# A change to a kernel

A Trainium2 kernel in raw Bass. Each change is traced through the code before it is run; then its result is given, and at the end why.

## The inputs

From the reference program:

~~~python
D_MODEL = 1024
BATCH = 1
SEQ = 1024
DEPTH = 1
MEM_LEN = 256
EPS = 1e-6
NEG = -1e30
MAX_POS_OFFSET = 4096
MLA_HEADS = 4
MLA_NOPE = 64
MLA_ROPE = 32
MLA_V = 64
MLA_Q_RANK = 192
MLA_KV_RANK = 128
MLA_OUT = MLA_HEADS * MLA_V
ROPE_THETA = 10000.0
LRU_WIDTH = 512
LRU_BLOCKS = 8
LRU_BLOCK = LRU_WIDTH // LRU_BLOCKS
CONV_W = 4
LRU_C = 8.0
DIFF_HEADS = 4
DIFF_DK = 32
DIFF_DV = 2 * DIFF_DK
DIFF_QK = DIFF_HEADS * 2 * DIFF_DK
DIFF_OUT = DIFF_HEADS * DIFF_DV
MIX_WIDTH = MLA_OUT + LRU_WIDTH + DIFF_OUT
IN_SPLITS = (
    MLA_Q_RANK,
    MLA_Q_RANK + MLA_KV_RANK,
    MLA_Q_RANK + MLA_KV_RANK + MLA_ROPE,
    MLA_Q_RANK + MLA_KV_RANK + MLA_ROPE + LRU_WIDTH,
    MLA_Q_RANK + MLA_KV_RANK + MLA_ROPE + 2 * LRU_WIDTH,
    MLA_Q_RANK + MLA_KV_RANK + MLA_ROPE + 2 * LRU_WIDTH + DIFF_QK,
    MLA_Q_RANK + MLA_KV_RANK + MLA_ROPE + 2 * LRU_WIDTH + 2 * DIFF_QK,
)
N_BUCKETS = 32
MAX_DIST = 128
CROSS_HEADS = 4
CROSS_DH = D_MODEL // CROSS_HEADS
~~~

The reference program's inputs, by name, type and shape:

~~~text
x: float32 [1, 1024, 1024]
mem: float32 [1, 256, 1024]
positions: int32 [1, 1024]
rel_bias: float32 [32, 4]
norm_mix: float32 [1, 1024]
w_in: float32 [1, 1024, 2144]
mla_q_norm: float32 [1, 192]
mla_w_uq: float32 [1, 192, 384]
mla_kv_norm: float32 [1, 128]
mla_w_ukv: float32 [1, 128, 512]
lru_conv_w: float32 [1, 4, 512]
lru_conv_b: float32 [1, 512]
lru_w_a: float32 [1, 8, 64, 64]
lru_b_a: float32 [1, 8, 64]
lru_w_x: float32 [1, 8, 64, 64]
lru_b_x: float32 [1, 8, 64]
lru_lambda: float32 [1, 512]
diff_lambda: float32 [1, 4, 32]
diff_norm: float32 [1, 64]
out_norm_mla: float32 [1, 256]
out_norm_lru: float32 [1, 512]
w_out: float32 [1, 1024, 1024]
norm_cross: float32 [1, 1024]
norm_mem: float32 [1, 1024]
w_cq: float32 [1, 1024, 1024]
w_ckv: float32 [1, 1024, 2048]
w_co: float32 [1, 1024, 1024]
norm_ffn: float32 [1, 1024]
peer_w_q: float32 [1, 1024, 1024]
peer_keys: float32 [1, 2, 128, 64]
peer_u: float32 [1, 16384, 1024]
peer_v: float32 [1, 16384, 1024]
norm_final: float32 [1024]
~~~

## The kernel

This version passes the check below. Parts that the changes do not touch are left out, as marked.

~~~python
import math
from contextlib import ExitStack
import concourse.bass as bass
import numpy as np
from concourse import mybir
F32 = mybir.dt.float32
I32 = mybir.dt.int32
U32 = mybir.dt.uint32
ALU = mybir.AluOpType
ACT = mybir.ActivationFunctionType
AX_X = mybir.AxisListType.X
P = 128
D = 1024
KT = D // P
SEQ = 1024
NB = SEQ // P
MEM = 256
# ... lines 18 to 20 left out
MLA_H, NOPE, ROPE, MLA_V = 4, 64, 32, 64
Q_RANK, KV_RANK = 192, 128
MLA_SCALE = 1.0 / math.sqrt(NOPE + ROPE)
ROPE_THETA = 10000.0
LRU_W, LRU_G, CONV_W = 512, 64, 4
# ... lines 26 to 32 left out
HEADS, NKEYS, TOPK = 8, 128, 16
EXPERTS = HEADS * TOPK
HALF = 512
W_RING = 7
G_RING = 8
STEP = 8
STEPS = EXPERTS // STEP
# ... lines 40 to 45 left out
_COLS = [("mix", KT), ("cross", KT), ("mem", KT), ("ffn", KT), ("qn", 2), ("kvn", 1), ("yn", KT), ("conv_w", CONV_W * LT),
         ("conv_b", LT), ("gate_b", 2 * LT), ("lam", LT), ("freq", 1), ("sign", 1)]
COL, N_COLS = {}, 0
# ... lines 49 to 60 left out
ROUND = 1.5 * 2.0 ** 23
PIECES = [("norm_mix", 1.5), ("project_0", 3.9), ("project_1", 5.9), ("project_2", 4.2), ("latents", 0.9),
          ("project_3", 4.2), ("project_4", 2.4), ("mla_up", 1.5), ("conv", 0.8), ("gates", 2.8), ("recur", 2.1),
# ... lines 64 to 70 stand in the diff
def sum_index(j):
    return j - j // SHARE
def spans():
    total, done, out = sum(n for _, n in PIECES), 0, []
    for name, n in PIECES:
# ... lines 76 to 86 stand in the diff
SUM_SLOTS = G_RING - G_RING // SHARE
FIRST = EXPERTS // 2
EARLY = G_RING
END = EXPERTS + SUM_LAG
def program(nc, x, wstream, columns, w_uq, w_ukv, w_gates, keys_t, ffn_gain, final_gain, mem, positions, pos_cols,
            rel_bias, diff_lambda, peer_u, peer_v, out):
    with ExitStack() as ctx:
# ... lines 94 to 101 left out
        w_ring = sb("w_ring", [P, W_RING, HALF])
        ident = sb("ident", [P, P])
# ... lines 104 to 116 left out
        x_next = sb("x_next", [P, D])
        x_cur = sb("x_cur", [P, D])
        h_cur = sb("h_cur", [P, D])
        xs = sb("xs", [P, D])
        hT = sb("hT", [P, KT, P])
        e0 = sb("e0", [P, D])
        e1 = sb("e1", [P, D])
        pT = sb("pT", [P, KT, P])
        bias_t = sb("bias_t", [P, 2, SEQ])
        x_in = bias_t[:, 1, :]
        feat_a = sb("feat_a", [P, KT * P])
# ... lines 128 to 132 left out
        small = sb("small", [P, 128])
# ... lines 134 to 173 left out
        ahead = rows[:, 13, :]
# ... lines 175 to 184 left out
        ps_t = [pb("ps_t0", 512), pb("ps_t1", 512)]
# ... lines 186 to 191 left out
        w_landed = [sem(f"w_landed{i}") for i in range(W_RING)]
# ... lines 193 to 205 left out
        handed = sem("handed")
        squared, scaled, turned, hT_made = sem("squared"), sem("scaled"), sem("turned"), sem("hT_made")
# ... lines 208 to 221 left out
        k_ps, k_out = sem("key_ps"), sem("key_out")
        g_arg, g_exp = sem("g_arg"), sem("g_exp")
        x_copied, gain_landed = sem("x_copied"), sem("gain_landed")
        x_handed, ids_handed, v_ids_handed = sem("x_handed"), sem("ids_handed"), sem("v_ids_handed")
# ... lines 226 to 230 left out
        fin_sum, fin_sq, fin_made, fin_stored = sem("fin_sum"), sem("fin_sq"), sem("fin_made"), sem("fin_stored")
        class Steps:
            def __init__(self, semaphore):
                self.sem, self.origin, self.n = semaphore, 0, 0
            def start(self, origin):
                self.origin, self.n = origin, 0
# ... lines 237 to 241 left out
            def run(self, eng, ins):
                self.note(ins)
                self.settle(eng)
        def ge(eng, semaphore, value):
            if isinstance(value, int) and value <= 0:
                return
            eng.wait_ge(semaphore, value)
# ... lines 249 to 252 left out
        def place(b, i):
            if isinstance(b, int) and b == 0 and i < IN_SLICES:
                return i
            return b * BLOCK_SLICES + (MEM_SLICES + i)
        def products(b, i):
            return i if isinstance(b, int) and b == 0 and i <= IN_SLICES else b * BLOCK_SLICES + (MEM_SLICES + i)
        def slot_of(n):
            return (n - MEM_SLICES) % W_RING
# ... lines 261 to 269 stand in the diff
                if self.bp is not None:
                    for p in range(self.at, r):
                        self.position(self.bp, p)
                elif self.opening is not None:
                    for p in range(self.at, r):
                        self.opening(p)
                self.at = max(self.at, r)
            def part(self, share):
                self.to(int(self.first + share * (self.last - self.first)))
# ... lines 279 to 284 stand in the diff
        def counter(eng, name):
# ... lines 286 to 294 stand in the diff
        block = ctx.enter_context(nc.Block())
        @block.sync
        def _(sp):
            def load_w(i, n):
                slot = slot_of(n) if isinstance(n, int) else (i - MEM_SLICES) % W_RING
                ge(sp, w_used, n - W_RING + 1)
                sp.dma_start(w_ring[:, slot, :], wstream[i]).then_inc(w_landed[slot], 16)
            sp.dma_start(cols[:, :], columns).then_inc(cols_in, 16)
            sp.dma_start(x_in[:, :], x[0:P, :]).then_inc(x_landed, 16)
            sp.dma_start(table[:, :], rel_bias.partition_broadcast(P)).then_inc(rows_in, 16)
            sp.dma_start(g_cur[:, 0:4 * DK], diff_lambda.partition_broadcast(P)).then_inc(rows_in, 16)
            for i in range(W_RING):
# ... lines 307 to 330 left out
            def store_rows():
# ... lines 332 to 337 left out
                with sp.Else():
                    for reg, value in ((row_at, P), (col_at, 0), (row_step, P), (col_step, 0)):
                        sp.reg_mov(reg, value)
                    with sp.Fori(0, NB) as b:
# ... lines 342 to 344 left out
                            sp.dma_start(bias_rows[h, bass.ds(b * P + P, P), 0:SEQ], rows[:, h, :]).then_inc(pre["stored"], 16)
                    sp.wait_ge(pre["stored"], 16 * (NB + 1) * (DIFF_H + 1))
# ... lines 347 to 353 stand in the diff
                at, left = sp.snap(row_at, min_val=0, max_val=SEQ), sp.snap(col_at, min_val=0, max_val=SEQ)
                sp.wait_ge(ones_made, 1)
                if turn == 1:
                    sp.wait_ge(x_copied, b + 1)
                else:
                    ge(sp, bias_used, b * (DIFF_H + 1) + max(turn - 1, 0))
                sp.dma_start(bias_t[:, turn % 2, :], bias_rows[h, bass.ds(at, P), bass.ds(left, SEQ)]).then_inc(bias_landed[turn % 2], 16)
                if h == DIFF_H - 1:
# ... lines 362 to 369 stand in the diff
            def load_rope(b):
                sp.wait_ge(ones_made, 1)
                ge(sp, q_rope, b)
                ge(sp, k_rope, b)
                sp.dma_start(rope_t[NOPE:NOPE + ROPE, :, :],
                             rope_d[:, :, bass.ds(b * P, P)].rearrange("c r t -> r c t")).then_inc(rope_landed, 16)
            per_tile = 2
            w_at = {"project_0": (0, 3), "project_1": (3, 7), "project_2": (7, 11), "project_3": (11, 15),
                    "project_4": (15, 17), "mix_out": (17, 25), "cross_q": (25, 33), "cross_out": (33, 41),
# ... lines 379 to 393 stand in the diff
                    store_rows()
                    load_bias(b, DIFF_H)
                    load_bias(b, 0)
# ... lines 397 to 403 stand in the diff
                    load_w(i, IN_SLICES + i)
                elif MEM_SLICES <= i < MEM_SLICES + W_RING:
# ... lines 406 to 412 stand in the diff
                sp.wait_ge(ones_made, 1)
                sp.wait_ge(ids_handed, 2 * b + 2)
                sp.dma_start(e1[:, :], final_gain.partition_broadcast(P)).then_inc(gain_landed, 16)
# ... lines 416 to 423 stand in the diff
        def _(pool):
            pool.memset(ident[:, :], 0.0).then_inc(pool_step, 1)
# ... lines 426 to 428 left out
            pool.affine_select(out=ident[:, :], in_=ident[:, :], compare_op=ALU.not_equal, fill=1.0, base=0,
# ... lines 430 to 486 left out
            with pool.Else():
# ... lines 488 to 501 left out
                pool.wait_ge(pre["steps"], 1)
                pool.wait_ge(pre["curve_ps"], 1)
                pool.iota(ahead.bitcast(I32), [[1, SEQ]], base=0, channel_multiplier=-1).then_inc(ahead_made, 1)
                pool.wait_ge(ahead_made, 1)
                pool.tensor_copy(ahead, ahead.bitcast(I32)).then_inc(ahead_made, 1)
# ... lines 507 to 540 left out
        def _(pe):
# ... lines 542 to 545 left out
            def block_slice(b, i):
# ... lines 547 to 552 left out
                pe.wait_ge(w_landed[slot], 16 * (BLOCK_SLICES // W_RING) * b + 16 * (ahead_of + i // W_RING + 1))
# ... lines 554 to 559 left out
            def turn_mem():
                for t in range(MT):
                    pe.wait_ge(pre["xs"], t + 1)
                    for k in range(KT):
                        ins = pe.transpose((ps_sum, ps_s)[t][:, k * P:(k + 1) * P], mem_x[t][:, k * P:(k + 1) * P], ident[:, :])
                    ins.then_inc(pre["turned"], 1)
            def mem_piece(i):
                if i == 0:
                    pe.wait_ge(pre["memT"], 2 * MT)
                if i < 2 * KT:
# ... lines 570 to 573 left out
                    at = (f // 2) % 2 * HALF + (f % 2) * MEM
                    for k in range(4):
                        kt = 4 * half + k
                        ins = pe.matmul(ps_sum[:, at:at + MEM], w[:, k, :], mem_t[:, kt, :], start=(kt == 0), stop=(kt == KT - 1))
# ... lines 578 to 586 left out
            def opening(p):
                if MEM_AT <= p < MEM_AT + MEM_SLICES:
                    mem_piece(p - MEM_AT)
# ... lines 590 to 598 stand in the diff
                    w = block_slice(b, 2 * i + half).rearrange("p (k c) -> p k c", k=4)
                    for k in range(4):
                        kt = 4 * half + k
                        ins = pe.matmul(dst, w[:, k, :], hT[:, kt, :], start=(kt == 0), stop=(kt == KT - 1))
                    ins.then_inc(w_used, 1)
            def project(b, g, first, n):
                if g == 0:
                    pe.wait_ge(hT_made, 6 * b + 2)
                if g >= 2:
                    pe.wait_ge(proj_out[g - 2], b + 1)
                for i in range(n):
                    pace.part(i / n)
                    dst = ps_p[g % 2][:, i * P:(i + 1) * P]
                    if g < 4:
                        col_tile(b, first + i, dst)
                    else:
                        for half in range(2):
                            w = block_slice(b, 2 * (first + i) + half).rearrange("p (k c) -> p k c", k=4)
                            for k in range(4):
                                kt = 4 * half + k
                                ins = pe.matmul(dst, hT[:, kt, :], w[:, k, :], start=(kt == 0), stop=(kt == KT - 1))
                            ins.then_inc(w_used, 1)
            def latents(b):
                pe.wait_ge(lat_sq, b + 1)
                sq = pT
                pe.matmul(ps_t[0][:, 0:P], ones[:, :], sq[:, 0, :], start=True, stop=False)
                pe.matmul(ps_t[0][:, 0:P], ones[0:64, :], sq[0:64, 1, :], start=False, stop=True)
                pe.matmul(ps_t[0][:, P:2 * P], ones[:, :], sq[:, 2, :], start=True, stop=True).then_inc(lat_sum, 1)
            def mla_up(b):
# ... lines 628 to 639 left out
                pe.matmul(ps_t[1][:, 0:MLA_H * MLA_V], latent_n[:, 2, :], wukv[:, 1, :], start=True, stop=True).then_inc(up_v, 1)
            def gates(b):
# ... lines 642 to 720 left out
            def mix_out(b):
# ... lines 722 to 755 left out
            def peer_scores(b):
                pe.wait_ge(q_out, 4 * b + 4)
                for g in range(2):
# ... lines 759 to 764 left out
                    ins.then_inc(k_ps, 1)
            front = {
                "norm_mix": lambda b: turn_x(b, 0), "latents": latents, "mla_up": mla_up, "gates": gates, "recur": recur,
                "join": join, "mix_out": mix_out, "norm_cross": lambda b: turn_x(b, 1),
                "cross_q": lambda b: queries(b, 0, 25), "cross_scores": cross_scores, "cross_mix": cross_mix,
                "cross_out": cross_out, "norm_ffn": lambda b: turn_x(b, 2), "peer_q": lambda b: queries(b, 1, 41),
                "peer_scores": peer_scores,
# ... lines 772 to 777 stand in the diff
            def add_row(bp, p):
                j = p - SUM_LAG
                if j >= 0 and not on_vector(j):
                    n = sum_index(j)
                    pe.wait_ge(diag_made, bp * SUM_ROWS + n + 1)
                    pe.wait_ge(v_landed[j % G_RING], bp * (16 * EXPERTS // G_RING) + 16 * (j // G_RING + 1))
                    if j == 0:
                        ge(pe, fin_sum, bp)
# ... lines 786 to 792 left out
            def first_project():
                project(0, 0, 0, 3)
                curves()
            def second_project():
                project(0, 1, 3, 4)
                turn_mem()
            def first_up():
                pe.wait_ge(consts_in, 80)
                pe.wait_ge(pre["curve"], DIFF_H)
                mla_up(0)
# ... lines 803 to 815 stand in the diff
        @block.scalar
        def _(act):
            def copy(dst, src, scale=1.0):
                return act.activation(dst, src, ACT.Copy, scale=scale)
# ... lines 820 to 829 stand in the diff
                    if t:
                        act.wait_ge(pre["square"], t)
                    act.activation(pT[:, :, :].rearrange("p a b -> p (a b)"), mem_x[t][:, :], ACT.Square,
                                   accum_out=small[:, 122 + t:123 + t]).then_inc(pre["square"], 1)
            def out_curves():
                act.wait_ge(pre["curve_ps"], 1)
                for h in range(DIFF_H):
                    copy(curve[h][:, 0:near], bc(ps_t[1][:, h * P:h * P + 1], [P, near]))
                    copy(curve[h][:, near:SEQ], ps_t[1][:, h * P:(h + 1) * P]).then_inc(pre["curve"], 1)
            def early_exps():
                act.wait_ge(pre["abs"], 1)
                act.activation(small[:, 12:12 + LT], small[:, 8:8 + LT], ACT.Exp, scale=-1.0).then_inc(pre["exp"], 1)
                act.wait_ge(pre["lamsum"], 1)
                act.activation(lam_t[:, 2:4], lam_t[:, 0:2], ACT.Exp).then_inc(pre["lamexp"], 1)
            def spread_angles():
                act.wait_ge(cols_in, 16)
                at, own = slice(COL["freq"], COL["freq"] + 2), slice(NOPE, NOPE + ROPE)
                for a in (0, 1, 3):
                    copy(cols[a * ROPE:(a + 1) * ROPE, at], cols[own, at]).then_inc(pre["spread"], 1)
# ... lines 849 to 857 left out
            def opening(p):
# ... lines 859 to 869 left out
            def project_0(b):
                pace.part(1)
                act.wait_ge(w_used, products(b, 6))
                copy(latent.rearrange("p a t -> p (a t)"), ps_p[0][:, 0:3 * P])
                copy(k_swap[NOPE:NOPE + ROPE, :], ps_p[0][96:128, P:2 * P]).then_inc(proj_out[0], 1)
            def project_1(b):
                pace.part(1)
                act.wait_ge(w_used, products(b, 14))
                copy(q_diff.rearrange("p a t -> p (a t)"), ps_p[1][:, 0:2 * P], DIFF_SCALE)
                copy(k_diff[:, :, bass.ds(b * P, P)], ps_p[1][:, 2 * P:4 * P].rearrange("p (a t) -> p a t", a=2)).then_inc(proj_out[1], 1)
            def project_2(b):
                pace.part(1)
                act.wait_ge(w_used, products(b, 22))
                copy(conv_in[:, :, CONV_W - 1:], ps_p[0][:, :].rearrange("p (a t) -> p a t", a=LT)).then_inc(proj_out[2], 1)
# ... lines 884 to 889 stand in the diff
                act.wait_ge(w_used, products(b, 34))
                copy(v_diff[:, bass.ds(b, 1), :].rearrange("p a c -> p (a c)"), ps_p[0][:, 0:2 * P]).then_inc(proj_out[4], 1)
            def mla_up(b):
                act.wait_ge(up_q, b + 1)
                copy(e1[NOPE:NOPE + ROPE, 0:512], ps_p[1][96:128, :]).then_inc(q_swap, 1)
# ... lines 895 to 898 left out
                copy(v_mla[:, bass.ds(b, 1), :].rearrange("p a c -> p (a c)"), ps_t[1][:, 0:MLA_H * MLA_V]).then_inc(kv_out, 1)
            def gates(b):
                pace.part(0.1)
                act.wait_ge(q_rope, b + 1)
                for a, dst in ((0, lru_t), (1, lru_i)):
                    act.wait_ge(gate_ps, 2 * b + a + 1)
                    for i in range(LT):
                        ins = act.activation(dst[:, i, :], ps_t[a][:, i * P:(i + 1) * P], ACT.Tanh,
# ... lines 907 to 918 left out
            def exp_scores(b, n, buf):
                act.wait_ge(s_max, 12 * b + n + 1)
                keys_n = key_tiles(b) * P
                act.activation(buf[:, 0:keys_n], buf[:, 0:keys_n], ACT.Exp, bias=small[:, 32 + n:33 + n],
                               accum_out=small[:, 48 + n:49 + n]).then_inc(s_exp, 1)
            def out_pT(b, m):
                n = key_tiles(b) // 2
                for g in range(2):
                    act.wait_ge(p_turned, 16 * b + (2 * m + g + 1))
                    copy(pT[:, n * g:n * g + n, :].rearrange("p a t -> p (a t)"), ps_t[g][:, 0:n * P]).then_inc(pT_made, 1)
# ... lines 929 to 939 left out
            def queries(b, n):
                for g in range(2):
                    pace.part((g + 1) / 2)
                    act.wait_ge(w_used, products(b, (50, 82)[n] + 8 * (g + 1)))
                    copy(feat_a[:, g * 512:(g + 1) * 512], ps_p[g][:, :], CROSS_SCALE if n == 0 else 1.0).then_inc(q_out, 1)
            def cross_scores(b):
                act.wait_ge(c_max, b + 1)
                for h in range(CROSS_H):
                    ins = act.activation(e0[:, h * MEM:(h + 1) * MEM], ps_s[:, h * MEM:(h + 1) * MEM], ACT.Exp,
                                         bias=small[:, 64 + h:65 + h], accum_out=small[:, 68 + h:69 + h])
                ins.then_inc(c_exp, 1)
            def cross_mix(b):
                pace.part(0.6)
                for g in range(2):
                    act.wait_ge(c_turned, 2 * b + g + 1)
                    copy(pT[:, 4 * g:4 * g + 4, :].rearrange("p a t -> p (a t)"), ps_t[g][:, :]).then_inc(c_pT, 1)
# ... lines 956 to 959 left out
            def peer_scores(b):
                for g in range(2):
                    act.wait_ge(k_ps, 2 * b + g + 1)
                    copy((e0, e1)[g][:, :], ps_s[:, :]).then_inc(k_out, 1)
# ... lines 964 to 967 left out
            front = {
                "norm_mix": lambda b: square_x(b, 0), "project_0": project_0, "project_1": project_1, "project_2": project_2,
                "project_3": project_3, "project_4": project_4, "mla_up": mla_up, "gates": gates,
# ... lines 971 to 976 stand in the diff
                front[f"diff_{h}"] = lambda b, h=h: diff(b, h)
            def position(bp, p):
                if p % STEP == STEP - 1 and p < EXPERTS:
                    s = p // STEP
                    act.wait_ge(u_used, bp * EXPERTS + (G_RING + (s + 1) * STEP))
                    act.activation(acts[:, s * STEP:(s + 1) * STEP], dots[:, s * STEP:(s + 1) * STEP], ACT.Gelu).then_inc(acts_made, 1)
                j = p - DIAG_LAG
                if 0 <= j < EXPERTS and not on_vector(j):
                    n = sum_index(j)
                    if j % STEP == 0:
                        act.wait_ge(coef_made, bp * STEPS + (j // STEP + 1))
                    act.wait_ge(v_used, bp * SUM_ROWS + (n + SUM_SLOTS - 3))
                    act.activation(diag[:, n % 4, :], ident[:, :], ACT.Copy, scale=coef[:, j:j + 1]).then_inc(diag_made, 1)
            def finish(bp):
                act.wait_ge(fin_sum, bp + 1)
                act.activation(e0[:, :], x_cur[:, :], ACT.Square, accum_out=out_stat[:, 0:1]).then_inc(fin_sq, 1)
                act.wait_ge(ones_made, 1)
                act.wait_ge(fin_made, bp + 1)
                act.dma_start(out[bass.ds(bp * P, P), :], x_cur[:, :]).then_inc(fin_stored, 16)
            def first_norm():
                square_x(0, 0)
                spread_angles()
                square_mem()
            def first_project():
                project_0(0)
                out_curves()
            def second_project():
                project_1(0)
                rope_sines()
# ... lines 1006 to 1018 stand in the diff
            pace.to(END)
            finish(NB - 1)
        @block.vector
        def _(dve):
            steps = Steps(dve_step)
            scores_waited, keys_waited, top_waited = (counter(dve, n) for n in ("scores_waited", "keys_waited", "top_waited"))
            def run(ins):
                steps.run(dve, ins)
            def rsqrt(y, v, t, step=run):
                step(dve.tensor_scalar(t.bitcast(I32), v.bitcast(I32), 1, None, ALU.logical_shift_right))
                step(dve.tensor_scalar(y.bitcast(I32), t.bitcast(I32), -1.0, float(0x5F3759DF), ALU.mult, ALU.add))
                for _ in range(3):
                    step(dve.scalar_tensor_tensor(t, y, -0.5, y, ALU.mult, ALU.mult))
                    step(dve.tensor_tensor(t, t, v, ALU.mult))
                    step(dve.scalar_tensor_tensor(y, t, 1.5, y, ALU.add, ALU.mult))
            prep = Steps(prep_step)
            lam4, neg4, e4, s4, q4, r4 = (small[:, 8 + LT * i:8 + LT * (i + 1)] for i in (0, 2, 1, 3, 4, 5))
# ... lines 1036 to 1044 left out
            def buckets():
# ... lines 1046 to 1056 left out
                for h in range(DIFF_H):
                    dve.tensor_scalar(on_diag[:, h, :], ident[:, :], by_away[:, h:h + 1], None, ALU.mult).then_inc(pre["on_diag"], 1)
            def scale_mem():
                for t in range(MT):
# ... lines 1061 to 1063 left out
                    dve.tensor_scalar(mem_x[t][:, :], mem_x[t][:, :], small[:, 125:126], None, ALU.mult).then_inc(pre["xs"], 1)
                    dve.wait_ge(pre["xs"], t + 1)
# ... lines 1066 to 1072 left out
            def positions_read():
# ... lines 1074 to 1097 left out
                prepare(dve.tensor_copy(flag[:, :], small[:, 127:128]))
                dve.nop().then_inc(pre["flag"], 1)
            def lambdas():
                dl, out_scratch = g_cur[:, 0:4 * DK], e1
# ... lines 1102 to 1106 left out
                dve.tensor_tensor(steps_t[:, :], table[:, DIFF_H:], table[:, 0:(BUCKETS - 1) * DIFF_H], ALU.subtract)\
                   .then_inc(pre["steps"], 1)
                dve.wait_ge(pre["lamsum"], 1)
            def decays():
# ... lines 1111 to 1121 left out
                prepare(dve.tensor_scalar(lru_c[:, 0:LT], r4, -4.0, None, ALU.mult))
                prepare(dve.tensor_scalar(lru_c[:, LT:2 * LT], r4, 4.0, None, ALU.mult))
                dve.wait_ge(pre["lamexp"], 1)
# ... lines 1125 to 1142 stand in the diff
                    dve.tensor_tensor(hT[:, 4 * g:4 * g + 4, :], ps_t[g][:, :].rearrange("p (a t) -> p a t", a=4),
                                      bc(col(gain, 4 * g, 4).unsqueeze(2), [P, 4, P]), ALU.mult).then_inc(hT_made, 1)
            def latents(b):
                dve.wait_ge(proj_out[0], b + 1)
                dve.tensor_tensor(pT[:, 0:3, :], latent, latent, ALU.mult).then_inc(lat_sq, 1)
                pace.part(0.7)
                dve.wait_ge(lat_sum, b + 1)
                steps.note(dve.tensor_scalar(pT[:, 3, :], ps_t[0][:, 0:P], 1.0 / Q_RANK, EPS, ALU.mult, ALU.add))
                run(dve.tensor_scalar(pT[:, 4, :], ps_t[0][:, P:2 * P], 1.0 / KV_RANK, EPS, ALU.mult, ALU.add))
                flat = pT[:, :, :].rearrange("p a t -> p (a t)")
                rsqrt(flat[:, 5 * P:7 * P], flat[:, 3 * P:5 * P], flat[:, 0:2 * P])
                dve.scalar_tensor_tensor(latent_n[:, 0, :], latent[:, 0, :], col("qn", 0), pT[:, 5, :], ALU.mult, ALU.mult)
                dve.scalar_tensor_tensor(latent_n[0:64, 1, :], latent[0:64, 1, :], col("qn", 1)[0:64, :], pT[0:64, 5, :],
                                         ALU.mult, ALU.mult)
                dve.scalar_tensor_tensor(latent_n[:, 2, :], latent[:, 2, :], col("kvn"), pT[:, 6, :], ALU.mult, ALU.mult)\
                   .then_inc(lat_n, 1)
            def mla_up(b):
                rr = slice(NOPE, NOPE + ROPE)
                dve.wait_ge(rope_landed, 16 * b + 16)
                steps.note(dve.tensor_tensor(pT[rr, 3, :], latent[rr, 1, :], rope_t[rr, 0, :], ALU.mult))
# ... lines 1163 to 1166 left out
                straight = e1[rr, 512:1024].rearrange("p (a t) -> p a t", a=MLA_H)
                swapped = e1[rr, 0:512].rearrange("p (a t) -> p a t", a=MLA_H)
# ... lines 1169 to 1174 left out
            def conv(b):
# ... lines 1176 to 1185 left out
            def gates(b):
# ... lines 1187 to 1213 left out
            def masked_max(b, n, buf, bias):
# ... lines 1215 to 1218 left out
                dve.tensor_scalar(small[:, 32 + n:33 + n], small[:, 16 + n:17 + n], -1.0, None, ALU.mult).then_inc(s_max, 1)
# ... lines 1220 to 1246 left out
            def join(b):
# ... lines 1248 to 1262 left out
                dve.tensor_tensor(o, o, bc(small[:, 96:100].unsqueeze(2), [P, DIFF_H, DV]), ALU.mult).then_inc(y_made, 1)
# ... lines 1264 to 1269 left out
            def add_out(b, first):
                for n in range(2):
                    pace.part((n + 1) / 2)
                    dve.wait_ge(w_used, products(b, first + KT * (n + 1)))
                    dve.tensor_tensor(x_next[:, n * 512:(n + 1) * 512], x_next[:, n * 512:(n + 1) * 512],
                                      ps_s[:, n * 512:(n + 1) * 512], ALU.add).then_inc(out_added, 1)
            def cross_scores(b):
                dve.wait_ge(c_ps, b + 1)
                run(dve.tensor_reduce(small[:, 60:64], ps_s[:, :].rearrange("p (h m) -> p h m", h=CROSS_H), AX_X, ALU.max))
                dve.tensor_scalar(small[:, 64:68], small[:, 60:64], -1.0, None, ALU.mult).then_inc(c_max, 1)
# ... lines 1280 to 1287 left out
            def top16(values, indices, sources, share0, share1):
                n = len(sources)
                for first in (0, 8):
# ... lines 1291 to 1293 left out
                    for v, s in zip(values, sources):
                        dve.max(v[:, first:first + 8], s).then_inc(top_step, 1)
                    part(1)
                    wait_more(dve, top_step, top_waited, n)
                    for v, i, s in zip(values, indices, sources):
                        dve.max_index(i[:, first:first + 8], v[:, first:first + 8], s).then_inc(top_step, 1)
                        if first == 0:
                            dve.match_replace(s, v[:, 0:8], s, -3.0e38).then_inc(top_step, 1)
                    wait_more(dve, top_step, top_waited, 2 * n if first == 0 else n)
            def top(b, g):
                pace.part(0.2)
                wait_more(dve, k_out, keys_waited, 1)
                at = range(8 * g, 8 * g + 8)
                top16([top_v[:, a, :] for a in at], [top_i[:, a, :] for a in at],
                      [(e0, e1)[g][:, k * NKEYS:(k + 1) * NKEYS] for k in range(8)], 0.2, 1.0)
            def choose(b, g):
# ... lines 1310 to 1326 left out
                steps.note(dve.tensor_scalar(pick_i[:, 0, c4], flat_i, 4, None, ALU.logical_shift_right))
# ... lines 1328 to 1344 left out
                run(dve.tensor_reduce(small[:, 106:106 + HEADS], g3, AX_X, ALU.add))
                run(dve.reciprocal(small[:, 114:114 + HEADS], small[:, 106:106 + HEADS]))
                run(dve.tensor_tensor(g3, g3, bc(small[:, 114:114 + HEADS].unsqueeze(2), [P, HEADS, TOPK]), ALU.mult))
# ... lines 1348 to 1354 stand in the diff
                dve.tensor_tensor(h_cur[:, :], xs[:, :], ffn_row[:, :], ALU.mult).then_inc(handed, 1)
                dve.wait_ge(handed, b + 1)
            def hand_over(b):
                dve.wait_ge(v_used, b * SUM_ROWS + SUM_SLOTS)
                dve.tensor_copy(ids_v[:, :], ids_next[:, :]).then_inc(v_ids_handed, 1)
                ge(dve, coef_made, b * STEPS)
                steps.note(dve.tensor_copy(g_cur[:, :], g_next[:, :]))
                ge(dve, fin_stored, 16 * b)
                dve.tensor_copy(x_cur[:, :], x_next[:, :]).then_inc(x_handed, 1)
                dve.wait_ge(x_handed, b + 1)
# ... lines 1365 to 1371 stand in the diff
                "choose_0": lambda b: choose(b, 0), "choose_1": lambda b: choose(b, 1),
            }
            for h in range(4):
                front[f"mla_{h}"] = lambda b, h=h: mla(b, h)
                front[f"diff_{h}"] = lambda b, h=h: diff(b, h)
            def multiply_row(bp, p):
                dve.wait_ge(u_landed[p % G_RING], bp * (16 * EXPERTS // G_RING) + 16 * (p // G_RING + 1))
                row = u_rows[:, p % G_RING, :]
                dve.tensor_tensor_reduce(row, row, h_cur[:, :], 1.0, 0.0, ALU.mult, ALU.add, dots[:, p:p + 1]).then_inc(u_used, 1)
# ... lines 1381 to 1387 stand in the diff
                    dve.wait_ge(v_landed[j % G_RING], bp * (16 * EXPERTS // G_RING) + 16 * (j // G_RING + 1))
                    dve.wait_ge(v_added, bp * (EXPERTS // SHARE) + (j + G_RING) // SHARE)
                    dve.wait_ge(coef_made, bp * STEPS + (j // STEP + 1))
# ... lines 1391 to 1393 left out
                if done >= STEP and done % STEP == 0 and done <= EXPERTS:
                    s = done // STEP - 1
                    dve.wait_ge(acts_made, bp * STEPS + s + 1)
                    a = slice(s * STEP, (s + 1) * STEP)
                    dve.tensor_tensor(coef[:, a], g_cur[:, a], acts[:, a], ALU.mult).then_inc(coef_made, 1)
            def finish(bp):
                dve.wait_ge(v_used, bp * SUM_ROWS + (SUM_ROWS + SUM_SLOTS))
                dve.wait_ge(v_added, bp * (EXPERTS // SHARE) + (EXPERTS + G_RING) // SHARE)
                dve.tensor_tensor(x_cur[:, :], x_cur[:, :], ps_sum[:, :], ALU.add).then_inc(fin_sum, 1)
# ... lines 1403 to 1409 stand in the diff
            dve.nop().then_inc(v_added, G_RING // SHARE)
            def first_latents():
# ... lines 1412 to 1415 left out
                lambdas()
                latents(0)
# ... lines 1418 to 1443 stand in the diff
           lru_w_a, lru_b_a, lru_w_x, lru_b_x, lru_lambda, diff_lambda, diff_norm, out_norm_mla, out_norm_lru, w_out,
           norm_cross, norm_mem, w_cq, w_ckv, w_co, norm_ffn, peer_w_q, peer_keys, peer_u, peer_v, norm_final):
# ... lines 1446 to 1456 left out
    at = np.cumsum([0, Q_RANK, KV_RANK, ROPE, LRU_W, LRU_W, 256, 256, 256])
    c_q, c_kv, k_r, x_l, g_l, q_d, k_d, v_d = (w[:, at[i]:at[i + 1]] for i in range(8))
# ... lines 1459 to 1466 left out
    for name, a in (("mix", norm_mix), ("cross", norm_cross), ("mem", norm_mem), ("ffn", norm_ffn), ("kvn", mla_kv_norm),
# ... lines 1468 to 1493 left out
    ins = {
        "x": A(x)[0], "wstream": wstream, "columns": columns, "w_uq": w_uq, "w_ukv": w_ukv, "w_gates": w_gates, "keys_t": keys_t,
        "ffn_gain": A(norm_ffn)[0], "final_gain": A(norm_final), "mem": A(mem)[0], "positions": A(positions)[0],
        "pos_cols": A(positions)[0].reshape(NB, P).T,
        "rel_bias": A(rel_bias).reshape(-1), "diff_lambda": A(diff_lambda)[0].reshape(-1), "peer_u": A(peer_u)[0],
        "peer_v": A(peer_v)[0],
    }
    ins = {k: np.ascontiguousarray(v) for k, v in ins.items()}
# ... lines 1502 to 1507 left out
~~~

## The check

Each version is built for the chip and then run in the instruction-level simulator with its race detector on. The run must end, and the outputs must be finite and agree with the reference within bounds. A version can fail by a data race, a semaphore race, a deadlock, NaN or inf, wrong values, a read of memory that it has not written, or a refusal by the build. The simulator fills memory that was never written with NaN and refuses most reads of bytes that still belong to an earlier tile.

## Change 1, to the kernel above

~~~diff
--- before.py
+++ after.py
@@ -64,7 +64,10 @@
           ("mla_0", 3.8), ("mla_1", 3.4), ("mla_2", 2.6), ("mla_3", 2.4), ("diff_0", 3.9), ("diff_1", 4.4),
           ("diff_2", 4.5), ("diff_3", 4.4), ("join", 1.4), ("mix_out", 8.9), ("norm_cross", 1.5), ("cross_q", 8.5),
           ("cross_scores", 0.8), ("cross_mix", 1.5), ("cross_out", 8.9), ("norm_ffn", 1.5), ("peer_q", 8.5),
-          ("peer_scores", 1.5), ("top_0", 3.9), ("choose_0", 7.5), ("top_1", 5.0), ("choose_1", 9.0)]
+          ("next_square", 0), ("peer_scores", 1.5), ("top_0", 3.9), ("next_norm", 0), ("next_0", 0), ("next_1", 0),
+          ("next_2", 0), ("choose_0", 7.5), ("next_3", 0), ("next_4", 0), ("top_1", 5.0), ("choose_1", 9.0)]
+FIRST_STAGES = ["norm_mix"] + [f"project_{g}" for g in range(5)]
+NEXT_STAGES = ["next_square", "next_norm"] + [f"next_{g}" for g in range(5)]
 FRONT_END = EXPERTS
 def on_vector(j):
     return j % SHARE == SHARE - 1
@@ -76,11 +79,12 @@
         out.append((name, FRONT_END * done / total, FRONT_END * (done + n) / total))
         done += n
     return out
+TENSOR_STOPS = VECTOR_STOPS = SCALAR_STOPS = None
 MEM_AT = 24
-LOOPS = [(1, 4, 4), (4, 6, 6), (6, NB, NB)]
+LOOPS = [(1, 4, 4), (4, 6, 6), (6, NB - 1, NB), (NB - 1, NB, NB)]
 GATE_LAG = 1
 DIAG_LAG = STEP + 2
-SUM_LAG = STEP + 3
+SUM_LAG = STEP + 5
 GATHER_LAG = STEP + 4
 SHARE = 8
 SUM_ROWS = EXPERTS - EXPERTS // SHARE
@@ -261,9 +265,10 @@
         def landings(n):
             return sum(1 for m in range(n + 1) if slot_of(m) == slot_of(n))
         class Pace:
-            def __init__(self, position, opening=None):
-                self.position, self.opening, self.at, self.bp = position, opening, 0, None
+            def __init__(self, position, opening=None, stops=None):
+                self.position, self.opening, self.stops, self.at, self.bp = position, opening, stops, 0, None
                 self.first = self.last = 0
+                self.ahead = iter(())
             def start(self, bp):
                 self.at, self.bp = 0, bp
             def to(self, r):
@@ -279,6 +284,8 @@
             def run(self, front, b):
                 for name, self.first, self.last in spans():
                     if name in front:
+                        if self.bp is not None:
+                            self.ahead = iter(())
                         self.part(0)
                         front[name](b)
                 self.to(FRONT_END)
@@ -286,9 +293,11 @@
             reg = eng.alloc_register(name)
             eng.reg_mov(reg, 0)
             return reg
+        def stages(front, last=False):
+            return {n: f for n, f in front.items() if n not in FIRST_STAGES and not (last and n in NEXT_STAGES)}
         wide = [NB]
         def key_tiles(b):
-            return 2 if isinstance(b, int) else wide[0]
+            return 2 if isinstance(b, int) and b == 0 else wide[0]
         def wait_more(eng, semaphore, waited, n):
             eng.wait_ge(semaphore, eng.snap(waited) + n)
             eng.reg_add(waited, waited, n)
@@ -347,7 +356,7 @@
                 sp.nop()
             def front_loads(b, c0, c1):
                 for i in range(c0, c1):
-                    if not isinstance(b, int) or i >= W_RING:
+                    if not (isinstance(b, int) and b == 0 and i < W_RING):
                         load_w(MEM_SLICES + i, place(b, i))
             def load_bias(b, h):
                 turn = (h + 1) % (DIFF_H + 1)
@@ -362,8 +371,6 @@
                     sp.reg_add(row_at, row_at, row_step)
                     sp.reg_sub(col_at, col_at, col_step)
             def load_x(b):
-                if isinstance(b, int):
-                    return
                 sp.wait_ge(ones_made, 1)
                 ge(sp, bias_used, b * (DIFF_H + 1) - 1)
                 sp.dma_start(x_in[:, :], x[bass.ds(b * P, P), :]).then_inc(x_landed, 16)
@@ -379,15 +386,19 @@
                     "peer_q": (41, 49)}
             ahead_slices = W_RING
             front = {n: (lambda b, r=r: front_loads(b, per_tile * r[0], per_tile * r[1])) for n, r in w_at.items()}
-            front["norm_mix"] = load_x
+            for g in range(5):
+                front[f"next_{g}"] = lambda b, g=g: front[f"project_{g}"](b + 1)
+            def cross_q(b):
+                load_x(b + 1)
+                front_loads(b, per_tile * 25, per_tile * 33)
             def project_3(b):
                 front_loads(b, per_tile * 11, per_tile * 15)
-                if isinstance(b, int):
+                if isinstance(b, int) and b == 0:
                     store_rope()
                 load_rope(b)
             def project_4(b):
                 front_loads(b, per_tile * 15, per_tile * 17)
-                if isinstance(b, int):
+                if isinstance(b, int) and b == 0:
                     for i in range(W_RING):
                         load_w(i, IN_SLICES + i)
                     store_curves()
@@ -397,7 +408,6 @@
                     return
                 load_bias(b, DIFF_H)
                 front_loads(b, per_tile * 17, per_tile * 17 + ahead_slices)
-                load_bias(b, 0)
             def opening(p):
                 i = p - MEM_AT + W_RING
                 if W_RING <= i < MEM_SLICES:
@@ -406,7 +416,7 @@
                     front_loads(0, IN_SLICES + (i - MEM_SLICES), IN_SLICES + (i - MEM_SLICES) + 1)
             def mix_out(b):
                 front_loads(b, per_tile * 17 + ahead_slices, per_tile * 25)
-            front["project_3"], front["project_4"], front["mix_out"] = project_3, project_4, mix_out
+            front["project_3"], front["project_4"], front["mix_out"], front["cross_q"] = project_3, project_4, mix_out, cross_q
             for h in range(1, DIFF_H):
                 front[f"diff_{h - 1}"] = lambda b, h=h: load_bias(b, h)
             def load_gain(b):
@@ -416,8 +426,13 @@
             pace = Pace(None, opening)
             pace.run(front, 0)
             pace = Pace(None)
-            with sp.Fori(1, NB) as b:
-                pace.run(front, b)
+            front["latents"] = lambda b: load_bias(b, 0)
+            with sp.Fori(1, NB - 1) as b:
+                pace.run(stages(front), b)
+                load_gain(b)
+            front["cross_q"] = lambda b: front_loads(b, per_tile * 25, per_tile * 33)
+            with sp.Fori(NB - 1, NB) as b:
+                pace.run(stages(front, last=True), b)
                 load_gain(b)
             sp.wait_ge(fin_stored, 16 * NB)
         @block.gpsimd
@@ -590,9 +605,10 @@
             def turn_x(b, n):
                 pace.part(0.6)
                 pe.wait_ge(scaled, 3 * b + n + 1)
+                src = xs if n else feat_a
                 for g in range(2):
                     for k in range(4):
-                        ins = pe.transpose(ps_t[g][:, k * P:(k + 1) * P], xs[:, (4 * g + k) * P:(4 * g + k + 1) * P], ident[:, :])
+                        ins = pe.transpose(ps_t[g][:, k * P:(k + 1) * P], src[:, (4 * g + k) * P:(4 * g + k + 1) * P], ident[:, :])
                     ins.then_inc(turned, 1)
             def col_tile(b, i, dst):
                 for half in range(2):
@@ -772,6 +788,8 @@
             }
             for g, (first, n) in enumerate([(0, 3), (3, 4), (7, 4), (11, 4), (15, 2)]):
                 front[f"project_{g}"] = lambda b, g=g, first=first, n=n: project(b, g, first, n)
+                front[f"next_{g}"] = lambda b, g=g, first=first, n=n: project(b + 1, g, first, n)
+            front["next_norm"] = lambda b: turn_x(b + 1, 0)
             for h in range(4):
                 front[f"mla_{h}"] = lambda b, h=h: mla(b, h)
                 front[f"diff_{h}"] = lambda b, h=h: diff(b, h)
@@ -803,13 +821,13 @@
             def first_mla():
                 pe.wait_ge(cleared, 6)
                 mla(0, 0)
-            pace = Pace(add_row, opening)
+            pace = Pace(add_row, opening, TENSOR_STOPS)
             pace.run(front | {"project_0": lambda b: first_project(), "project_1": lambda b: second_project(),
                               "mla_up": lambda b: first_up(), "mla_0": lambda b: first_mla()}, 0)
             for first, last, wide[0] in LOOPS:
                 with pe.Fori(first, last) as b:
                     pace.start(b - 1)
-                    pace.run(front, b)
+                    pace.run(stages(front, last=first == NB - 1), b)
                     pace.to(END)
             pace.start(NB - 1)
             pace.to(END)
@@ -820,10 +838,9 @@
             def square_x(b, n):
                 if n == 0:
                     act.wait_ge(x_landed, 16 * b + 16)
-                    ge(act, handed, b)
                 else:
                     act.wait_ge(out_added, 4 * b + 2 * n)
-                act.activation(xs[:, :], (x_in if n == 0 else x_next)[:, :], ACT.Square, accum_out=small[:, n:n + 1]).then_inc(squared, 1)
+                act.activation((xs if n else e1)[:, :], (x_next if n else x_in)[:, :], ACT.Square, accum_out=small[:, n:n + 1]).then_inc(squared, 1)
             def square_mem():
                 for t in range(MT):
                     act.wait_ge(mem_in, 16 * MT)
@@ -884,6 +901,7 @@
             def project_3(b):
                 pace.part(1)
                 act.wait_ge(w_used, products(b, 30))
+                ge(act, handed, b)
                 act.activation(gelu_g.rearrange("p a t -> p (a t)"), ps_p[1][:, :], ACT.Gelu).then_inc(proj_out[3], 1)
             def project_4(b):
                 pace.part(1)
@@ -971,6 +989,8 @@
                 "norm_cross": lambda b: square_x(b, 1), "cross_q": lambda b: queries(b, 0), "cross_scores": cross_scores,
                 "cross_mix": cross_mix, "norm_ffn": lambda b: square_x(b, 2), "peer_q": lambda b: queries(b, 1),
                 "peer_scores": peer_scores, "choose_1": choose,
+                "next_square": lambda b: square_x(b + 1, 0), "next_0": lambda b: project_0(b + 1),
+                "next_1": lambda b: project_1(b + 1), "next_2": lambda b: project_2(b + 1), "next_4": lambda b: project_4(b + 1),
             }
             for h in range(4):
                 front[f"mla_{h}"] = lambda b, h=h: mla(b, h)
@@ -1006,13 +1026,14 @@
             def first_exps():
                 early_exps()
                 project_4(0)
-            pace = Pace(position, opening)
+            pace = Pace(position, opening, SCALAR_STOPS)
             pace.run(front | {"norm_mix": lambda b: first_norm(), "project_0": lambda b: first_project(),
                               "project_1": lambda b: second_project(), "project_4": lambda b: first_exps()}, 0)
+            front["latents"] = project_3
             for first, last, wide[0] in LOOPS:
                 with act.Fori(first, last) as b:
                     pace.start(b - 1)
-                    pace.run(front, b)
+                    pace.run(stages(front, last=first == NB - 1), b)
                     pace.to(END)
                     finish(b - 1)
             pace.start(NB - 1)
@@ -1125,18 +1146,35 @@
                 prepare(dve.tensor_tensor(lam_t[:, 4:5], lam_t[:, 3:4], lam_t[:, 2:3], ALU.subtract))
                 prepare(dve.tensor_scalar(lam_t[:, 5:6], lam_t[:, 4:5], LAM_INIT, None, ALU.subtract))
                 dve.nop().then_inc(pre["decays"], 1)
-            def scale_x(b, n):
+            def root_x(b, n, at):
                 pace.part(0.3)
                 dve.wait_ge(squared, 3 * b + n + 1)
                 run(dve.tensor_scalar(small[:, 4:5], small[:, n:n + 1], 1.0 / D, EPS, ALU.mult, ALU.add))
-                rsqrt(small[:, 5:6], small[:, 4:5], small[:, 6:7])
+                rsqrt(small[:, at:at + 1], small[:, 4:5], small[:, 6:7])
+            def copy_x(b):
+                dve.tensor_copy(x_next[:, :], x_in[:, :]).then_inc(x_copied, 1)
+            def scale_x(b, n, at):
                 if n == 0:
-                    dve.tensor_scalar(xs[:, :], x_in[:, :], small[:, 5:6], None, ALU.mult).then_inc(scaled, 1)
-                    dve.tensor_copy(x_next[:, :], x_in[:, :]).then_inc(x_copied, 1)
+                    ge(dve, k_ps, 2 * b)
+                    dve.tensor_scalar(feat_a[:, :], x_in[:, :], small[:, at:at + 1], None, ALU.mult).then_inc(scaled, 1)
                 else:
-                    dve.tensor_scalar(xs[:, :], x_next[:, :], small[:, 5:6], None, ALU.mult).then_inc(scaled, 1)
+                    dve.tensor_scalar(xs[:, :], x_next[:, :], small[:, at:at + 1], None, ALU.mult).then_inc(scaled, 1)
             def norm(b, n, gain):
-                scale_x(b, n)
+                root_x(b, n, 5)
+                scale_x(b, n, 5)
+                gain_x(b, n, gain)
+            def first_norm():
+                root_x(0, 0, 7)
+                scale_x(0, 0, 7)
+                copy_x(0)
+                gain_x(0, 0, "mix")
+            def next_norm(b):
+                scale_x(b, 0, 7)
+                gain_x(b, 0, "mix")
+            def later_latents(b):
+                copy_x(b)
+                latents(b)
+            def gain_x(b, n, gain):
                 pace.part(0.7)
                 for g in range(2):
                     dve.wait_ge(turned, 6 * b + 2 * n + g + 1)
@@ -1348,7 +1386,7 @@
             def hand_first_ids(b):
                 dve.tensor_copy(ids_u[:, 0:FIRST], ids_next[:, 0:FIRST]).then_inc(ids_handed, 1)
             def hand_ids(b):
-                if isinstance(b, int):
+                if isinstance(b, int) and b == 0:
                     dve.wait_ge(consts_in, 80)
                 dve.wait_ge(u_used, b * EXPERTS + G_RING)
                 dve.tensor_copy(ids_u[:, FIRST:], ids_next[:, FIRST:]).then_inc(ids_handed, 1)
@@ -1365,7 +1403,8 @@
                 dve.wait_ge(v_ids_handed, b + 1)
                 steps.settle(dve)
             front = {
-                "norm_mix": lambda b: norm(b, 0, "mix"), "latents": latents, "mla_up": mla_up, "conv": conv, "gates": gates,
+                "norm_mix": lambda b: first_norm(), "latents": later_latents, "mla_up": mla_up, "conv": conv, "gates": gates,
+                "next_square": lambda b: root_x(b + 1, 0, 7), "next_norm": lambda b: next_norm(b + 1),
                 "recur": recur, "join": join, "mix_out": lambda b: add_out(b, 34), "norm_cross": lambda b: norm(b, 1, "cross"),
                 "cross_scores": cross_scores, "cross_mix": cross_mix, "cross_out": lambda b: add_out(b, 66),
                 "norm_ffn": lambda b: norm(b, 2, "ffn"), "top_0": lambda b: top(b, 0), "top_1": lambda b: top(b, 1),
@@ -1381,7 +1420,7 @@
             def position(bp, p):
                 if EARLY <= p < EXPERTS:
                     multiply_row(bp, p)
-                if EXPERTS <= p < EXPERTS + EARLY and not isinstance(bp, int):
+                if EXPERTS <= p < EXPERTS + EARLY and not (isinstance(bp, int) and bp == NB - 1):
                     multiply_row(bp + 1, p - EXPERTS)
                 j = p - SUM_LAG
                 if j >= 0 and on_vector(j):
@@ -1403,7 +1442,7 @@
                 dve.wait_ge(fin_sq, bp + 1)
                 run(dve.tensor_scalar(out_stat[:, 1:2], out_stat[:, 0:1], 1.0 / D, EPS, ALU.mult, ALU.add))
                 rsqrt(out_stat[:, 2:3], out_stat[:, 1:2], out_stat[:, 3:4])
-                dve.wait_ge(gain_landed, 16 * bp + (0 if isinstance(bp, int) else 16))
+                dve.wait_ge(gain_landed, 16 * bp + (0 if isinstance(bp, int) and bp == NB - 1 else 16))
                 dve.scalar_tensor_tensor(x_cur[:, :], x_cur[:, :], out_stat[:, 2:3], e1[:, :], ALU.mult, ALU.mult)\
                    .then_inc(fin_made, 1)
             dve.nop().then_inc(u_used, G_RING)
@@ -1418,26 +1457,26 @@
                 decays()
                 dve.wait_ge(cleared, 2)
             first_columns()
-            pace = Pace(position)
+            pace = Pace(position, None, VECTOR_STOPS)
             pace.run(front | {"latents": lambda b: first_latents()}, 0)
             hand_ids(0)
             for p in range(EARLY):
                 multiply_row(0, p)
             hand_over(0)
-            first_steps = steps.n
-            finish_steps = 12
+            first_steps, norm_steps, finish_steps = steps.n, 12, 12
+            block_steps = first_steps - norm_steps + finish_steps
             for first, last, wide[0] in LOOPS:
                 with dve.Fori(first, last) as b:
-                    steps.start(b * (first_steps + finish_steps) - finish_steps)
+                    steps.start(b * block_steps + (first_steps - block_steps))
                     pace.start(b - 1)
-                    pace.run(front, b)
+                    pace.run(stages(front, last=first == NB - 1), b)
                     hand_ids(b)
                     pace.to(END)
                     finish(b - 1)
                     hand_over(b)
-                    assert steps.n == first_steps + finish_steps, (steps.n, first_steps)
+                    assert steps.n == block_steps - norm_steps * (first == NB - 1), (steps.n, block_steps)
             pace.start(NB - 1)
-            steps.start(NB * first_steps + (NB - 1) * finish_steps)
+            steps.start(first_steps + (NB - 1) * block_steps - norm_steps)
             pace.to(END)
             finish(NB - 1)
 def kernel(x, mem, positions, rel_bias, norm_mix, w_in, mla_q_norm, mla_w_uq, mla_kv_norm, mla_w_ukv, lru_conv_w, lru_conv_b,
~~~

### Trace

1. The diff, in order.
- `PIECES` gains zero-length `next_square`, `next_norm`, `next_0..4`; `FIRST_STAGES` and `NEXT_STAGES` are new.
- `LOOPS` splits off block 7. `SUM_LAG` goes 11 to 13, so `END` goes 139 to 141.
- `Pace` gains unused-looking `stops` and `ahead`. `stages()` filters fronts. Integer tests become `b == 0` or `bp == NB-1`.
- SP: `load_x(b+1)` moves to `cross_q` (x_in = bias_t[:,1]); `next_g` loads w_ring, rope and bias for b+1; `load_bias(b,0)` moves to `latents`.
- PE: `turn_x` n=0 reads `feat_a`; `next_*` fill ps_t and ps_p early.
- ACT: the square of x writes `e1`; the `handed` wait moves to `project_3`, which runs at `latents` for b>=1.
- DVE: `root_x` and `scale_x` split, small[:,7] holds the root, `copy_x` moves to `latents`, step counts change.

2. Spans. A stage of n=0 has first = last, so `part` inside it moves nothing. The other lengths and the total are unchanged, so for b>=1 the skipped first stages make one jump at `latents` and one at `mla_up`. Every row position is still visited in order.

3. Lag. Can ACT and PE block each other? ACT makes diag for j at position j+10 and waits v_used >= bp*112 + n+7-3. With the initial credit of 7, rows up to n-4 must be summed. Row j-4 is summed at PE position j+9, one below ACT's j+10 (j-5 when a vector row lies between, still lower). PE position p needs diag of p-13, made at ACT position p-3. The cycle has positive slack. A stage in which ACT goes to its end L needs PE only to about L-2. In ACT's `latents`, PE waits only for `lat_sq` from DVE, whose `proj_out[0]` came in the previous block, and PE reaches L at `mla_up`'s part(0). In `queries`, PE needs weights and hT, then its next part(0) reaches L. No cycle is seen in the printed lines.

4. The gathers. GATHER_LAG is 12 while the sum is now at j+13. If the gather at position p waits for row p-12, PE sums it at p+1. PE there needs diag and coef for that row, which are based on u rows near p. The ring holds 8 u rows, and the first coefficient of j=0 is due before position 10. The Pool lines are left out; the printed slack does not produce a cycle. Last row: j=127 at p=140 < END=141. Early rows p=128..135 still lie below END.

5. x_in. `load_x(b+1)` waits bias_used >= 5(b+1)-1 = 5b+4. For b=0 that is 4: turns 0..3 are used, and slot 1 holds turns 1 and 3. Turn 4 uses slot 0. It closes. Next write of slot 1: `load_bias(b,0)`, turn 1, waits x_copied >= b+1. `copy_x(b)` follows square (via `squared`) and scale on DVE, so all three readers are covered. In block 0, `first_norm` copies before `load_bias(0,0)`.
The mask for b+1, turn 0, is loaded at `next_4` after bias_used >= 5b+5. Its order after h=3's row-register update is the same as before.

6. Weights. In block 0, `next_0` calls `front_loads(1,0,6)`. `place(1,0)` = BLOCK_SLICES+MEM_SLICES, following slice 97 of peer_q. The loads then run 0..34 followed by 34..41 at `next_4`; the highest needs w_used through slice 33, which PE does in `next_4`. `products(1,6)` takes the general formula. The lambda looks up `front["project_3"]` when called, so it meets the replaced functions. Rope for b+1 waits q_rope >= b+1, already met in block b. Is anything circular with `load_gain`? It waits ids_handed 2b+2 after these loads, and `hand_ids` does not need the gain. Closed.

7. feat_a. Last readers in block b are PE's peer_scores; `ge(dve, k_ps, 2*b)` called with b+1 demands 2b+2, both groups. Block 0 asks 0 and nothing has been written by queries yet. PE waits scaled = 3(b+1)+1, and later cross queries follow the projections' w_used.

8. e1. Square into e1 follows attention's use, with ACT waiting out_added and squared chains. The gain DMA into e1 of an earlier block was awaited by DVE's `finish`, and ACT's `finish` waited fin_made. Could the square's write to e1 be unordered with ACT's own later copy into e1? `square_mem` has an explicit wait between two writes of pT, so it matters. The copy to e1 is group 1, after k_ps >= 2b+2. Group 1 reuses ps_s, which group 0's copy reads; that copy follows the square on ScalarE's strict FIFO and increments k_out. The PE wait on k_out is in left-out lines, but the single ps_s makes it necessary to the earlier version as well. The gain DMA still waits for ids_handed after top_1. In block 0, `lambdas` writes e1 after DVE has waited `squared`. Whether mem_x aliases e1 or feat_a is in left-out lines.

9. PSUM. `next_3` puts gate values in ps_p[1] after proj_out[1] >= b+2. PE `next_4` uses ps_p[0] after proj_out[2]. Peer scores use ps_s, and nothing printed between uses ps_p[1]. ACT drains it at `latents`. The next writer is PE's `mla_up`, whose wait is left out: a wait on proj_out[3] is sound, a wait only on proj_out[4] would not be, since 4 now precedes 3. ps_t for turn_x follows the hT reads of norm_ffn. hT is rewritten only after `turned`, which PE issues after peer_q in order.

10. xs. Its reader `hand_ids(b-1)` gives handed = b. ACT's `project_3` now has `ge(act, handed, b)`. The cross square comes later still. ACT waits in block b-1 for nothing that DVE gives after that, so no deadlock: `hand_ids` needs DVE's own u_used and, in block 0, consts_in.

11. Early overwrites: latent, q_diff, k_diff block b+1, conv_in[3:], v_diff b+1 are written after block b's latents, conv and diff, which ACT follows through out_added and k_ps. x_next is not touched until `copy_x`, after x_handed.

12. Steps. Norm is 1 + 2 + 9 = 12. Block 0 has the first norm and the next one. A middle block loses 12 and gains finish's 12, so block_steps = first_steps. Origin for b=1 is first_steps. The last block drops next_square's 12, matching the assert. The final origin is first + 7*block - 12. Sequences for squared (3b+n+1), scaled and turned keep their order. small[:,7] is not used by another printed line between root and scale.

13. Weighing. No printed line gives a certain fault. The riskiest new access is the early write of x_in and its long life; bias_used 5b+4 and x_copied b+1 close it. The remaining doubt is PE's left-out wait before ps_p[1] in mla_up, and hidden aliases of e1 and feat_a. The matching of gelu_g with `handed` and the exact step counts agree with a complete rework. The forecast is a pass.

Verdict before the run: it passes the check (chance of passing: 69 in 100).

### Result

The version passed the check.

## Why change 1 passed

A near version failed with a data race:

~~~text
RaceCondition: Single-core race (core 0)
READ(e1) without proper synchronization with prior op WRITE(e1) that updates gain_landed to 96, but this READ only waited on gain_landed >= 80. The prior op is SDMA packets on HWDGE queue of SP (qSPDynamicHW) engines 0,1,2,3,4,5,6,7,8,9,10,11,12,13,14,15 (#841 on engine 0).
Prior Instruction I-1102 :  SP DMACopy wait:S[ids_handed]>=R[SP_tmp_1099] out=[dt.float32@e1_set:[[1024, 128], [1, 1024]]] in=[dt.float32@in_final_gain_set:[[0, 128], [1, 1024]]] queue=qSPDynamicHW mode=Copy oob_is_err=True cce_op=AluOpType.bypass single_packet=False ant_dge_precooked=True  update:S[gain_landed]+=16
[cut]
~~~

From that version to this one:

~~~diff
--- before.py
+++ after.py
@@ -298,5 +298,5 @@
         wide = [NB]
         def key_tiles(b):
-            return 2 if isinstance(b, int) else wide[0]
+            return 2 if isinstance(b, int) and b == 0 else wide[0]
         def wait_more(eng, semaphore, waited, n):
             eng.wait_ge(semaphore, eng.snap(waited) + n)
@@ -1387,5 +1387,5 @@
                 dve.tensor_copy(ids_u[:, 0:FIRST], ids_next[:, 0:FIRST]).then_inc(ids_handed, 1)
             def hand_ids(b):
-                if isinstance(b, int):
+                if isinstance(b, int) and b == 0:
                     dve.wait_ge(consts_in, 80)
                 dve.wait_ge(u_used, b * EXPERTS + G_RING)
@@ -1421,5 +1421,5 @@
                 if EARLY <= p < EXPERTS:
                     multiply_row(bp, p)
-                if EXPERTS <= p < EXPERTS + EARLY and not isinstance(bp, int):
+                if EXPERTS <= p < EXPERTS + EARLY and not (isinstance(bp, int) and bp == NB - 1):
                     multiply_row(bp + 1, p - EXPERTS)
                 j = p - SUM_LAG
@@ -1443,5 +1443,5 @@
                 run(dve.tensor_scalar(out_stat[:, 1:2], out_stat[:, 0:1], 1.0 / D, EPS, ALU.mult, ALU.add))
                 rsqrt(out_stat[:, 2:3], out_stat[:, 1:2], out_stat[:, 3:4])
-                dve.wait_ge(gain_landed, 16 * bp + (0 if isinstance(bp, int) else 16))
+                dve.wait_ge(gain_landed, 16 * bp + (0 if isinstance(bp, int) and bp == NB - 1 else 16))
                 dve.scalar_tensor_tensor(x_cur[:, :], x_cur[:, :], out_stat[:, 2:3], e1[:, :], ALU.mult, ALU.mult)\
                    .then_inc(fin_made, 1)
~~~

The easiest place to break was the split of `LOOPS` into `(6, NB - 1, NB), (NB - 1, NB, NB)`, two loops of one trip each. Lines that tested `isinstance(bp, int)` meant only the epilogue, `finish(NB - 1)`. The near message shows the test matching early: its read waited for 80 = 16 * 5 + 0, so bp was 5 and b was 6. `load_gain` has then issued its sixth DMA into `e1`, which raises `gain_landed` to 96. Most likely a one-trip `Fori` hands out a plain integer.

The passing line adds `and bp == NB - 1`. It waits for 96 at bp = 5 and 112 at bp = 6. At bp = 7 it waits for 112, the total of the seven loads. The rule comes from the Trainium skill's DMA page: a reader must wait for the transfer's full increment. The passing kernel before the change had a two-trip last loop, so only the epilogue met the test.

The same correction keeps `key_tiles` at `wide[0]` and the early `multiply_row(bp + 1, p - EXPERTS)` in blocks 6 and 7, and limits the `consts_in` wait to block 0. The `consts_in` wait is already met after block 0, so repeating it would be harmless; the other two faults alone were not run. The corrected lines hold whether b is an integer or a register value.

On a chip. No chip run of this version is shown, and a pass in the simulator leaves that open.

The trace in hindsight. The forecast was right. Steps 5 to 9 and 12 carried it, but no step traced the one-trip loops: step 1 only noted "Integer tests become `b == 0` or `bp == NB-1`".

Step 10 is false: "ACT waits in block b-1 for nothing that DVE gives after that". ACT's `finish(b-2)` waits for `fin_sum` and `fin_made`, which DVE gives after `hand_ids(b-1)`. No cycle follows, because ACT needs `handed` = b only later, in block b.

Steps 4 (Pool gathers), 8 (`k_out` wait, aliases) and 9 (the wait in `mla_up`) rested on left-out lines or a guess. The pass settles those doubts for the simulator only.

To carry over. When a loop is split so that a part has one trip, check every `isinstance(b, int)` test for both an integer and a register index, and recompute each wait it selects, such as 16 * bp against 16 * bp + 16.
